# A change to a kernel

A Trainium2 kernel in raw Bass for eight cores. Each change is traced through the code before it is run; then its result is given, and at the end why.

## The inputs

From the reference program:

~~~python
D_MODEL = 1024
BATCH = 1
SEQ = 1024
DEPTH = 1
CHUNK = 64
LEFT_CHUNKS = 8
BAND = (LEFT_CHUNKS + 1) * CHUNK
REL_CLIP = 128
REL_TABLE = CHUNK + REL_CLIP
RWKV_HEAD_DIM = 64
RWKV_WIDTH = D_MODEL
RWKV_HEADS = RWKV_WIDTH // RWKV_HEAD_DIM
DECAY_LORA = 64
ICLR_LORA = 64
GATE_LORA = 160
RWKV_IN = 3 * RWKV_WIDTH + DECAY_LORA + ICLR_LORA + GATE_LORA
ATT_HEAD_DIM = 64
ATT_WIDTH = D_MODEL
ATT_HEADS = ATT_WIDTH // ATT_HEAD_DIM
IN_WIDTH = RWKV_IN + 3 * ATT_WIDTH + 2 * D_MODEL
MEM_TOKENS = 256
MEM_HEADS = 4
MEM_WIDTH = D_MODEL // 2
MEM_HEAD_DIM = MEM_WIDTH // MEM_HEADS
FFN_HIDDEN = ((8 * D_MODEL) // 3 + 255) // 256 * 256
NORM_EPS = 1e-6
GROUP_NORM_EPS = 64e-5
MASK_VALUE = -1e30
kernel_name = "hybrid_rwkv7_chunkattn_gated_block"
_drawn_inputs = setup_inputs
def setup_inputs(seed: int = 0) -> dict:
    key = jax.random.key(seed)
    ks = iter(jax.random.split(key, 48))
    def nrm(shape, scale):
        return jax.random.normal(next(ks), shape, jnp.float32) * scale
    def gain(width=D_MODEL):
        return 1.0 + nrm((DEPTH, width), 0.02)
    L = DEPTH
    return {
        "x": nrm((BATCH, SEQ, D_MODEL), 1.0),
        "mem": nrm((BATCH, MEM_TOKENS, D_MODEL), 1.0),
        "g_pre_mix": gain(),
        "g_post_mix": gain(),
        "w_in": nrm((L, D_MODEL, IN_WIDTH), D_MODEL ** -0.5),
        "shift_mix": jax.random.uniform(next(ks), (L, RWKV_IN), jnp.float32),
        "decay_base": jax.random.uniform(next(ks), (L, RWKV_WIDTH), jnp.float32, -6.0, -1.0),
        "decay_up": nrm((L, DECAY_LORA, RWKV_WIDTH), DECAY_LORA ** -0.5),
        "iclr_base": nrm((L, RWKV_WIDTH), 0.5),
        "iclr_up": nrm((L, ICLR_LORA, RWKV_WIDTH), ICLR_LORA ** -0.5),
        "gate_up": nrm((L, GATE_LORA, RWKV_WIDTH), GATE_LORA ** -0.5),
        "key_norm_scale": 0.85 + nrm((L, RWKV_WIDTH), 0.02),
        "key_iclr_scale": 1.0 + nrm((L, RWKV_WIDTH), 0.02),
        "bonus_scale": nrm((L, RWKV_HEADS, RWKV_HEAD_DIM), 0.1),
        "lnx_w": gain(RWKV_WIDTH),
        "lnx_b": nrm((L, RWKV_WIDTH), 0.02),
        "rel_bias": nrm((L, ATT_HEADS, REL_TABLE), 0.1),
        "w_branch_a": nrm((L, RWKV_WIDTH, D_MODEL), RWKV_WIDTH ** -0.5),
        "w_branch_b": nrm((L, ATT_WIDTH, D_MODEL), ATT_WIDTH ** -0.5),
        "w_out": nrm((L, D_MODEL, D_MODEL), D_MODEL ** -0.5),
        "g_pre_cross": gain(),
        "g_post_cross": gain(),
        "g_mem": gain(),
        "w_q_mem": nrm((L, D_MODEL, MEM_WIDTH), D_MODEL ** -0.5),
        "w_kv_mem": nrm((L, D_MODEL, 2 * MEM_WIDTH), D_MODEL ** -0.5),
        "w_o_mem": nrm((L, MEM_WIDTH, D_MODEL), MEM_WIDTH ** -0.5),
        "g_pre_ffn": gain(),
        "g_post_ffn": gain(),
        "w_ffn_in": nrm((L, D_MODEL, 2 * FFN_HIDDEN), D_MODEL ** -0.5),
        "w_ffn_out": nrm((L, FFN_HIDDEN, D_MODEL), FFN_HIDDEN ** -0.5),
    }
def setup_inputs(seed=0):
    import zlib
    import numpy as np
    out = dict(_drawn_inputs(seed))
    spreads = {}
    factors = {'g_post_mix': 3.771,
     'key_norm_scale': 3.572,
     'key_iclr_scale': 3.351,
     'lnx_w': 3.913,
     'lnx_b': 3.724,
     'rel_bias': 5.006,
     'g_pre_cross': 4.537,
     'g_post_cross': 12.656,
     'g_mem': 2.949,
     'g_pre_ffn': 3.923,
     'g_post_ffn': 26.455}
    for name, (base, spread) in spreads.items():
        noise = np.random.default_rng([zlib.crc32(name.encode()), seed]).standard_normal(out[name].shape)
        drawn = base * np.exp(spread * noise) if base else spread * noise
        out[name] = __import__('jax').numpy.asarray(drawn.astype(out[name].dtype))
    for name, factor in factors.items():
        out[name] = (out[name] * factor).astype(out[name].dtype)
    return out
~~~

## The kernel

This version passes the check below. Parts that the changes do not touch are left out, as marked.

~~~python
from contextlib import ExitStack
import numpy as np
import concourse.bass as bass
from concourse import mybir
F32 = mybir.dt.float32
F32R = mybir.dt.float32r
ALU = mybir.AluOpType
ACT = mybir.ActivationFunctionType
AX = mybir.AxisListType
P = 128
CORES = 8
D = 1024
SEQ = 1024
KT = D // P
NT = SEQ // P
HALF = 512
PAIRS = D // P
C = 64
NC = SEQ // C
OWN = SEQ - P
N = 64
# ... lines 22 to 25 left out
BAND = BANDT * P
# ... lines 27 to 30 left out
MEM = 256
MH = 4
FFN = 2816
FFT = FFN // P
FN = 352
EXP_HALF = 0.6065306597126334
EPS = 1e-6
GN_EPS = 64e-5
# ... lines 39 to 52 left out
Q_PRE = PAIRS * PP
# ... lines 54 to 59 left out
BLOCK_ORDER = [(name, i) for i in range(PAIRS) for name in PAIR_BLOCKS]
# ... lines 61 to 66 left out
RAWS, SPLITS = 2, 2
SQRT_SET, SIGMOID_SET, EXP_SET, SILU_SET = "sqrt_and_others", "sigmoid_and_others", "natural_log_exp_and_others", "silu_and_others"
# ... lines 69 to 89 left out
PLACES = {f"seq{n}": ["0"] for n in range(1, 15)}
# ... lines 91 to 107 left out
    scan, after = 1 <= i <= PAIRS, i >= 2
# ... lines 109 to 132 left out
    def sb(self, name, shape, dt=F32, ctx=None):
        return (ctx or self.ctx).enter_context(self.nc.sbuf_tensor(name, shape, dt))
    def sem(self, *names):
        found = [self.ctx.enter_context(self.nc.semaphore(n)) for n in names]
        return found if len(found) > 1 else found[0]
# ... lines 138 to 143 left out
        e.ident = e.consts[:, C_ID:C_ID + P]
# ... lines 145 to 148 left out
        e.sgate = e.sb("sig_gate", [P, 2, P])
        e.yb = e.sb("att_out", [P, PAIRS, P])
        e.sg = e.sb("gates", [P, 2, D])
        e.mem_k, e.mem_v = (e.sb(n, [P, SEQ]) for n in ("mem_k", "mem_v"))
        e.psum = ctx.enter_context(nc.psum_tensor("banks", [P, 8 * HALF], F32))
        e.ps = [e.psum[:, b * HALF:(b + 1) * HALF] for b in range(8)]
# ... lines 155 to 174 left out
        junk = e.sb("squares", [P, D], ctx=ctx)
        st = e.sb("stats", [P, 2, NT], ctx=ctx)
        ext = e.sb("ext", [2 * PAIRS, EXT], ctx=ctx)
        x_in = [e.sem(f"x_in{i}") for i in range(NT)]
        par_in, rel_in, squared, ms_made, sd_made, rs_made, x_normed, transposed, hi_made, lo_made, ext_made = e.sem(
            "par_in", "rel_in", "squared", "ms_made", "sd_made", "rs_made", "x_normed", "transposed", "hi_made", "lo_made", "ext_made")
        bank = lambda kt: e.ps[kt % 8]
        cols = lambda g: slice(g * HALF, (g + 1) * HALF)
# ... lines 183 to 268 left out
    done = sum(n for at, n in LEVELS_AT.items() if at < slot)
    return range(done, done + LEVELS_AT.get(slot, 0))
def mix_phase(e, mix):
    nc, d = e.nc, e.d
    sb = lambda name, shape, dt=F32: e.sb(name, shape, dt, mix)
# ... lines 274 to 296 left out
    st = sb("state", [P, 2, N])
    kT, vT, mask = (sb(n, [P, BAND]) for n in ("att_k", "att_v", "att_mask"))
    pr, bias = (sb(n, [P, 2, BAND]) for n in ("probs", "bias"))
    Bm = pr[:].rearrange("p j c -> p (j c)")[:, 0:SEQ].rearrange("p (t m) -> p t m", m=P)
    wide = lambda t: (t if isinstance(t, bass.AP) else t[:]).rearrange("p n k -> p (n k)")
    pT = [wide(T)[:, 0:BAND], wide(FA)[:, 0:BAND]]
    vtm = sb("att_v_tok", [P, BANDT, P])
    qT = sb("att_q", [P, P])
    top, less_top, sums, parts = (sb(n, [P, 2]) for n in ("att_max", "att_less_max", "att_sums", "att_parts"))
# ... lines 306 to 310 left out
    each = lambda ap, n: ap.rearrange("p (c t) -> p c t", t=1).broadcast_to([P, ap.shape[1], n])
# ... lines 312 to 345 left out
        for place in PLACES[name]:
            eng.wait_ge(filled[place], counts[place, name, i])
    def taken_out(eng, name, i):
        for place in PLACES[name]:
            eng.wait_ge(emptied[place], counts[place, name, i])
    def product_done(eng, name, i):
        place = PLACES[name][-1]
# ... lines 353 to 418 left out
        tt = nc.gpsimd.tensor_tensor
# ... lines 420 to 476 left out
    def _(pe):
        mm, tr = nc.tensor.matmul, nc.tensor.transpose
# ... lines 479 to 496 left out
        def step(name, i):
# ... lines 498 to 593 left out
            elif name in ("TV", "TB", "TQ", "TK"):
                src = {"TB": bt, "TK": kt_, "TQ": kq, "TV": vz}[name]
# ... lines 596 to 707 left out
    def _(act):
        go = nc.scalar.activation
# ... lines 710 to 726 left out
        def last_pair(name, i):
            part = int(name[-1]) if name[-1].isdigit() else 0
# ... lines 729 to 746 left out
        def scan(name, i):
            place = PLACES[name][0]
            filled_with(act, name, i)
            if name == "A":
                for q in range(BLK):
                    part = slice(q * B32, (q + 1) * B32)
# ... lines 753 to 769 left out
        def next_pair(name, i):
# ... lines 771 to 784 left out
            elif name in ("up0", "up1"):
                part = int(name[2])
# ... lines 787 to 847 left out
        def memory(name, i):
            part = int(name[-1]) if name[-1].isdigit() else 0
# ... lines 850 to 913 left out
    def _(vec):
        tt, ts, stt = nc.vector.tensor_tensor, nc.vector.tensor_scalar, nc.vector.scalar_tensor_tensor
        def shift(dst, mix_, name, i):
            src = two_of(name)
# ... lines 918 to 931 left out
        def last_pair(name, i):
            if name == "sc":
                vec.wait_ge(bias_masked, i)
                filled_with(vec, name, i)
                for j, place in ((0, U_), (1, "0")):
                    b = BANKS_OF[place][0]
                    nc.vector.tensor_tensor_reduce(out=pr[:, j], in0=e.psum[:, b * HALF:b * HALF + BAND], in1=bias[:, j], scale=1.0, scalar=-3e38, op0=ALU.add, op1=ALU.max,
                                                   accum_out=top[:, j:j + 1]).then_inc(emptied[place], 1)
# ... lines 940 to 968 left out
        def memory(name, i):
            part = int(name[-1]) if name[-1].isdigit() else 0
# ... lines 971 to 985 left out
        def levels(i, slot):
# ... lines 987 to 989 left out
            for s in cleared_at(slot):
                below, pairs = B32 - 1 - s, s // 2 + 1
                W = W_lane[:, 0:below * pairs].rearrange("p (i c) -> p i c", c=pairs)
                row = T_lane[:, s:s + 1, 0:pairs].broadcast_to([P, below, pairs])
# ... lines 994 to 997 left out
        def scan(name, i):
# ... lines 999 to 1007 left out
            elif name == "B":
                filled_with(vec, name, i)
                tt(Bs[:], by_chunk(two_of(name)), many(const(C_LOW, C), NB), ALU.mult).then_inc(emptied[T_], 1)
            elif name == "own":
                filled_with(vec, name, i)
                upto = const(C_UPEQ, C).rearrange("p (j a t) -> p j a t", j=1, a=1).broadcast_to([P, 2, 2, C])
                src = two_of(name).rearrange("p (j a t) -> p j a t", j=2, t=C)[:, :, 0:2]
                tt(own[:], src, upto, ALU.mult).then_inc(emptied[X_], 1)
# ... lines 1016 to 1026 left out
            elif name == "X32":
                filled_with(vec, name, i)
                ts(X32[:], by_chunk(two_of(name))[:, :, 0:B32], -1.0, None, ALU.mult).then_inc(emptied[T_], 1)
            elif name == "KE":
                filled_with(vec, name, i)
                taken_out(vec, "TK", i)
                tt(by_head(Km), by_head(Km), two_of(name).rearrange("p (j c k) -> p j c k", j=2, k=N), ALU.subtract).then_inc(emptied[X_], 1)
            elif name == "ownK":
                filled_with(vec, name, i)
                tt(Kr[:], own[:, :, 1], by_bank(two_of(name))[:, :, 0:C], ALU.subtract).then_inc(emptied[U_], 1)
            elif name == "ownQ":
                filled_with(vec, name, i)
                tt(Gr[:], by_bank(rt[:, (i - 1) % 2]), by_bank(two_of(name))[:, :, 0:C], ALU.subtract).then_inc(emptied[T_], 1)
            elif name == "QE":
                filled_with(vec, name, i)
                tt(GT[:].rearrange("p h c k -> p (h c) k"), many(const(C_EYE, N), NB), by_chunk(two_of(name)), ALU.subtract).then_inc(emptied[U_], 1)
            elif name == "H":
                filled_with(vec, name, i)
                scale = lam[:, (i - 1) % 3].rearrange("p (c h k) -> p h c k", h=2, k=1).broadcast_to([P, 2, NT, N])
                tt(H[:], two_of(name).rearrange("p (h c k) -> p h c k", h=2, k=N), scale, ALU.mult).then_inc(emptied[X_], 1)
        ts(om[:], e.par[:], -1.0, 1.0, ALU.mult, ALU.add).then_inc(om_made, 1)
# ... lines 1048 to 1076 left out
                if 1 <= i <= PAIRS:
                    levels(i, slot)
                for name in states[1:]:
                    state(name, i)
UNITS = [("wa", 8), ("wo", 8), ("cq", 4), ("co", 4)]
# ... lines 1082 to 1091 stand in the diff
    after = {}
    for k, u in enumerate(SPLIT_UNITS):
        if k >= SPLIT_RING:
            used = max([SPLIT_UNITS[k - SPLIT_RING]] + [w for w in WHOLE_UNITS if w <= u - RING])
            after.setdefault(used, []).append(k)
    return after
# ... lines 1098 to 1105 stand in the diff
        sb = lambda name, shape, dt=F32: e.sb(f"tail_{name}", shape, dt, ctx)
        ring = sb("w_ring", [P, RING, 2 * HALF])
# ... lines 1108 to 1137 stand in the diff
        width_of = lambda u: 2 * (FN if FFN_UNITS[0] <= u < FFN_UNITS[1] else HALF)
        def low_made(eng, k):
            eng.wait_ge(w_lo, k + 1)
        @block.sync
        def _(sp):
            def unit(u):
                if u >= RING:
                    if u - RING in WHOLE_UNITS:
                        sp.wait_ge(u_done, u - RING + 1)
                    else:
                        low_made(sp, SPLIT_UNITS.index(u - RING))
                f0, f1 = FFN_UNITS
                if f0 <= u < f1:
                    sp.dma_start(ring[:, u % RING, 0:2 * FN], d["ffn_units"][u - f0]).then_inc(u_in[u % RING], 16)
                else:
# ... lines 1153 to 1161 stand in the diff
            def unit(u, banks, lhs, width, kts, first, last_kt):
                to = e.ps[banks][:, 0:width]
                if u in WHOLE_UNITS:
                    pe.wait_ge(u_in[u % RING], 16 * (u // RING + 1))
                    for n, kt in enumerate(kts):
                        last = mm(to, lhs(kt), ring[:, u % RING, n * width:(n + 1) * width], start=kt == first, stop=kt == last_kt)
                else:
                    k = SPLIT_UNITS.index(u)
                    low_made(pe, k)
                    for n, kt in enumerate(kts):
                        hi, lo = lhs(kt)
                        w_high, w_low = (w[:, k % SPLIT_RING, n * width:(n + 1) * width] for w in (whi, wlo))
                        mm(to, hi, w_high, start=kt == first, stop=False)
# ... lines 1175 to 1186 stand in the diff
                        pe.wait_ge(ready, before + steps * (k // 4 + 1))
# ... lines 1188 to 1230 stand in the diff
                    pe.wait_ge(hidT_lo, n - 1)
                for k, t in enumerate(new_tiles(n)):
                    last = tr(e.ps[4 + n % 2][:, k * P:(k + 1) * P], hid[:, t * P:(t + 1) * P], e.ident)
                last.then_inc(hidT_mm, 1)
            for n in range(FFN // FN):
                if n >= 2:
                    pe.wait_ge(hid_made, n - 1)
# ... lines 1238 to 1252 stand in the diff
            def load_rows(rows, done):
                for n in rows:
                    act.dma_start(rowg[:, n % ROW_PLACES], bass.AP(tensor=d["g_rows"].tensor, offset=n * D, ap=[[0, P], [1, D]])).then_inc(done, 16)
            def split(k):
                u = SPLIT_UNITS[k]
                act.wait_ge(u_in[u % RING], 16 * (u // RING + 1))
# ... lines 1259 to 1343 stand in the diff
            def split(k):
                u = SPLIT_UNITS[k]
# ... lines 1346 to 1378 stand in the diff
            ts(gst[:, 0], gst[:, 0], -1.0 / N, None, ALU.mult).then_inc(gn, 1)
            gn_done("mean")
            tt(heads(y[:]), heads(y[:]), each(gst[:, 0], N), ALU.add).then_inc(gn, 1)
            gn_done("center")
# ... lines 1383 to 1442 stand in the diff
                vec.wait_ge(hidT_copied, n + 1)
# ... lines 1444 to 1466 stand in the diff
def units_of(w, width=HALF):
# ... lines 1468 to 1473 stand in the diff
    c[:, C_ID:C_ID + P] = r == t
    c[:, C_LOW:C_LOW + C] = t[:, :C] < r % C
    c[:, C_UPEQ:C_UPEQ + C] = r % C <= t[:, :C]
    c[:, C_EYE:C_EYE + N] = r % N == np.arange(N)[None, :]
# ... lines 1478 to 1481 left out
def inverse_start():
    row, pair = np.arange(B32)[:, None], np.arange(B32 // 2)[None, :]
    lanes = [row == 2 * pair + lane % B32 // NB for lane in range(P)]
    return np.stack(lanes).reshape(P, B32 * B32 // 2).astype(np.float32)
def attention_mask(core):
    row, col = np.arange(P)[:, None], np.arange(BAND)[None, :]
    seen = (col >= row // CH * CH) & (col < LEFT + (row // CH + 1) * CH) & (core * P + P - BAND + col >= 0)
    return np.where(seen, 0.0, MASKED).astype(np.float32)
def lay_out(i):
    a = {k: v[0] for k, v in i.items()}
    win = a["w_in"]
    cols = lambda s, n: win[:, s:s + n]
    base = 3 * D + 288
    r, k, v = (blocks_of(cols(n * D, D)) for n in range(3))
    aq, ak, av = (blocks_of(cols(base + n * D, D)) for n in range(3))
    lora = np.zeros((D, LORA_BLOCKS * P), win.dtype)
    lora[:, 0:288] = cols(3 * D, 288)
    by_name = {"k": k, "r": r, "v": v, "ak": ak, "av": av, "aq": aq}
# ... lines 1500 to 1506 stand in the diff
    gate_up[0], gate_up[1, :32] = a["gate_up"][:P], a["gate_up"][P:]
    lora_up = np.concatenate([a["decay_up"], a["iclr_up"]]).reshape(P, PAIRS, P).transpose(1, 0, 2)
    sm = a["shift_mix"]
    rows = np.stack([sm[0:D], sm[D:2 * D], sm[2 * D:3 * D], a["decay_base"], a["iclr_base"], a["key_norm_scale"], a["key_iclr_scale"], a["bonus_scale"].reshape(-1)])
# ... lines 1511 to 1538 left out
~~~

## The check

Each version is built for the chip and then run in the instruction-level simulator with its race detector on. The run must end, and the outputs must be finite and agree with the reference within bounds. A version can fail by a data race, a semaphore race, a deadlock, NaN or inf, wrong values, a read of memory that it has not written, or a refusal by the build. The simulator fills memory that was never written with NaN and refuses most reads of bytes that still belong to an earlier tile. The race detector takes semaphore waits and drains, with what follows from them, as order. Queue order serves between TensorE's matmuls and transposes, except in the row-tile case below; on another engine it does not order a compute instruction's write after an earlier compute instruction's read, whatever the distance. It also counts as data races, when nothing orders them, two engines on one PSUM bank and 32-partition quadrant, reads included; two matmuls from different row tiles of one tiling mode into one bank and quadrant; and two Pool instructions in which different Q7 cores both read or both write the same 16 partitions, the cores being counted from each operand's start partition. A wait on an engine's compute instruction covers its earlier compute instructions. Most reads of SBUF or PSUM bytes last written under another tensor's name are refused, padding included.

## Change 1, to the kernel above

~~~diff
--- before.py
+++ after.py
@@ -1082,10 +1082,11 @@
 UNITS += [(f"f{n}{s}", 4) for n in range(FFN // FN) for s in "gu"] + [("fd", FFT)]
 FIRST = {name: sum(k for _, k in UNITS[:n]) for n, (name, _) in enumerate(UNITS)}
 LAST = {name: FIRST[name] + k for name, k in UNITS}
+MIDDLE = {name: FIRST[name] + k // 2 for name, k in UNITS}
 N_UNITS = sum(k for _, k in UNITS)
 FFN_UNITS = (FIRST["f0g"], FIRST["fd"])
 RING, SPLIT_RING = 9, 4
-WHOLE = ("co",)
+WHOLE = ("cq", "co")
 SPLIT_UNITS = [u for name, k in UNITS if name not in WHOLE for u in range(FIRST[name], FIRST[name] + k)]
 WHOLE_UNITS = [u for name, k in UNITS if name in WHOLE for u in range(FIRST[name], FIRST[name] + k)]
 def splits_after():
@@ -1098,8 +1099,9 @@
 SPLITS_AFTER = splits_after()
 (ROW_LNW, ROW_LNB, ROW_POST_MIX, ROW_PRE_CROSS, ROW_POST_CROSS, ROW_PRE_FFN, ROW_POST_FFN) = range(7)
 GAIN_ROWS, ROW_PLACES = 7, 5
-NORM_ROWS = [n % ROW_PLACES for n in (ROW_POST_MIX, ROW_PRE_CROSS, ROW_POST_CROSS, ROW_PRE_FFN, ROW_POST_FFN)]
-GN_STEPS = ["sum", "mean", "center", "square", "var", "ms", "rs", "scale", "gain", "add"]
+GN_STEPS = ["sum", "mean", "center", "square", "var", "scale", "gain", "add"]
+(NORM_POST_MIX, NORM_PRE_CROSS, NORM_POST_CROSS, NORM_PRE_FFN, NORM_POST_FFN) = range(5)
+EARLY_DOWN = 4
 def tail_phase(e):
     nc, d = e.nc, e.d
     with ExitStack() as ctx:
@@ -1108,30 +1110,39 @@
         whi, wlo = (sb(n, [P, SPLIT_RING, 2 * HALF], F32R) for n in ("w_high", "w_low"))
         rowg = sb("gain_rows", [P, ROW_PLACES, D])
         x, tmp, mixed = (sb(n, [P, D]) for n in ("x_own", "scaled_rows", "merged"))
-        junk = tmp
+        both_gains, x_gained = sb("both_gains", [P, D]), sb("x_gained", [P, D])
         sg = e.sg
-        ahi, alo = (sb(n, [P, 2, KT, P], F32R) for n in ("act_high", "act_low"))
+        ahi, alo = (sb(n, [P, KT, P], F32R) for n in ("act_high", "act_low"))
+        hT = sb("cross_in_T", [P, KT, P])
         km, vm = e.mem_k[:].rearrange("p (h t) -> p h t", h=MH), e.mem_v[:].rearrange("p (t n) -> p t n", t=2)
-        q, qT, oT = sb("cross_q", [P, MH * P]), sb("cross_q_T", [P, MH, P]), sb("cross_out", [P, MH, P])
-        pr, pT = sb("cross_probs", [P, MH, MEM]), sb("cross_probs_T", [P, MH * 2, P])
+        qT, oT = sb("cross_q_T", [P, MH, P]), sb("cross_out", [P, MH, P])
+        pr, pT = sb("cross_probs", [P, MH, MEM]), sb("cross_probs_T", [P, MH, 2 * P])
         hid = sb("ffn_hidden", [P, FFN])
         gup = hid[:, 0:2 * D].rearrange("p (t d) -> p t d", t=2)
         hid_hi, hid_lo = (sb(n, [P, FFT, P], F32R) for n in ("ffn_hidden_high", "ffn_hidden_low"))
-        st, gst, sm = sb("stats", [P, 16]), sb("group_stats", [P, 4, 2 * PAIRS]), sb("cross_small", [P, 4, MH])
+        st, gst, sm = sb("norm_stats", [P, 5, 5]), sb("group_stats", [P, 4, 2 * PAIRS]), sb("cross_small", [P, 4, MH])
+        eps = sb("eps", [P, 2])
         u_in = [e.sem(f"u_in{s}") for s in range(RING)]
         w_hi, w_lo, bonus_made, y_gated, scaled_b = e.sem("u_high", "u_low", "bonus_made", "y_gated", "scaled_b")
         yT_lo, mT_lo, hT_lo, hidT_lo = e.sem("yT_low", "mT_low", "hT_low", "hidT_low")
         u_done, rows_in, rows_in2, rows_in3, gup_in, x_in, out_done = e.sem("u_done", "rows_in", "rows2_in", "rows3_in", "gup_in", "x_own_in", "out_done")
-        n_sq, n_ms, n_root, n_rs, n_scaled, x_made, xn_made = e.sem("n_sq", "n_ms", "n_root", "n_rs", "n_scaled", "residual_made", "xn_made")
-        gn, gn_root, gate_mm = e.sem("gn", "gn_root", "gate_mm")
+        eps_set, n_sq, x_made, hx_made, gains_made = e.sem("eps_set", "n_sq", "residual_made", "hx_made", "gains_made")
+        gained_rows, gained_u, out_made, final_gained = e.sem("gained_rows", "gained_u", "out_made", "final_gained")
+        gn, gn_ln, gn_root, gate_mm = e.sem("gn", "gn_ln", "gn_root", "gate_mm")
         yT_mm, yT_copied, merged, mT_mm, mT_copied, hT_mm, hT_copied = e.sem("yT_mm", "yT_copied", "merges", "mT_mm", "mT_copied", "hT_mm", "hT_copied")
-        q_copied, qT_mm, qT_copied, s_mm, s_max, s_exp, s_norm, pT_mm, pT_copied, o_mm, o_copied = e.sem(
-            "q_copied", "qT_mm", "qT_copied", "s_mm", "s_max", "s_exp", "s_norm", "pT_mm", "pT_copied", "o_mm", "o_copied")
+        cT_mm, q_mm, qT_copied, s_mm, s_max, s_exp, s_norm, pT_mm, pT_copied, o_mm, o_copied, s_sums = e.sem(
+            "cT_mm", "q_mm", "qT_copied", "s_mm", "s_max", "s_exp", "s_norm", "pT_mm", "pT_copied", "o_mm", "o_copied", "s_sums")
+        cT_copied = e.sem("cT_copied0", "cT_copied1")
         silu, hid_made, hidT_mm, hidT_copied = e.sem("silu_made", "hid_made", "hidT_mm", "hidT_copied")
         span = lambda b, n: e.psum[:, b * HALF:b * HALF + n]
         wide = lambda t: (t if isinstance(t, bass.AP) else t[:]).rearrange("p k t -> p (k t)")
         heads = lambda ap: ap.rearrange("p (h n) -> p h n", n=N)
         each = lambda ap, n: ap.rearrange("p (c t) -> p c t", t=1).broadcast_to([P, ap.shape[1], n])
+        half = lambda h: slice(h * HALF, (h + 1) * HALF)
+        gain_row = lambda n: rowg[:, n % ROW_PLACES]
+        s_bank, q_bank, pT_bank = (6, 7, 3, 2), (4, 5, 4, 5), (0, 1, 4, 5)
+        stat = lambda n, what: st[:, n, what:what + 1]
+        (SUM0, SUM1, BIAS, LOG, RS) = range(5)
         tiles_after = [(n + 1) * FN // P for n in range(FFN // FN)]
         new_tiles = lambda n: range(tiles_after[n - 1] if n else 0, tiles_after[n])
         block = ctx.enter_context(nc.Block())
@@ -1153,9 +1164,10 @@
                     sp.dma_start(ring[:, u % RING], d["units"][u if u < f0 else u - (f1 - f0)]).then_inc(u_in[u % RING], 16)
             for u in range(N_UNITS):
                 unit(u)
-            sp.wait_ge(x_made, 3)
-            sp.dma_start(e.out, x[:]).then_inc(out_done, 16)
-            sp.wait_ge(out_done, 16)
+            for h in range(2):
+                sp.wait_ge(out_made, h + 1)
+                sp.dma_start(e.out[:, half(h)], x[:, half(h)]).then_inc(out_done, 16)
+            sp.wait_ge(out_done, 32)
         @block.tensor
         def _(pe):
             mm, tr = nc.tensor.matmul, nc.tensor.transpose
@@ -1175,12 +1187,14 @@
                         mm(to, lo, w_high, start=False, stop=False)
                         last = mm(to, hi, w_low, start=False, stop=kt == last_kt)
                 last.then_inc(u_done, 1)
+            def gemm_unit(name, n, bank, lhs, kts):
+                side, k = divmod(n, kts // 2)
+                unit(FIRST[name] + n, bank + side, lhs, HALF, (2 * k, 2 * k + 1), 0, kts - 1)
             def gemm(name, bank, lhs, kts, ready=None, before=0):
-                for n in range(LAST[name] - FIRST[name]):
-                    k = n // 2
-                    if ready and n % 4 == 0:
-                        pe.wait_ge(ready, before + n // 4 + 1)
-                    unit(FIRST[name] + n, bank + n % 2, lhs, HALF, (2 * k, 2 * k + 1), 0, kts - 1)
+                for n in range(kts):
+                    if ready and n < kts // 2 and n % 2 == 0:
+                        pe.wait_ge(ready, before + n // 2 + 1)
+                    gemm_unit(name, n, bank, lhs, kts)
             def transposed(src, ready, before, done, steps=1):
                 for k in range(KT):
                     if k % 4 == 0:
@@ -1188,43 +1202,62 @@
                     last = tr(span(0, D)[:, k * P:(k + 1) * P], src[:, k * P:(k + 1) * P], e.ident)
                     if k % 4 == 3:
                         last.then_inc(done, 1)
-            place = lambda n: lambda kt: (ahi[:, n, kt], alo[:, n, kt])
+            place = lambda kt: (ahi[:, kt], alo[:, kt])
             pe.wait_ge(gup_in, 16)
             for h in range(2):
-                cols = slice(h * HALF, (h + 1) * HALF)
-                mm(e.ps[h], e.sgate[:, 0], gup[:, 0, cols], start=True, stop=False)
-                last = mm(e.ps[h], e.sgate[0:32, 1], gup[0:32, 1, cols], start=False, stop=True)
+                mm(e.ps[h], e.sgate[:, 0], gup[:, 0, half(h)], start=True, stop=False)
+                last = mm(e.ps[h], e.sgate[0:32, 1], gup[0:32, 1, half(h)], start=False, stop=True)
             last.then_inc(gate_mm, 1)
             transposed(e.y_tok, y_gated, 0, yT_mm)
-            gemm("wa", 2, place(0), KT, yT_lo)
+            gemm("wa", 2, place, KT, yT_lo)
             transposed(mixed, merged, 0, mT_mm, 2)
-            gemm("wo", 2, place(0), KT, mT_lo)
-            transposed(tmp, xn_made, 0, hT_mm)
-            for n in range(4):
-                if n % 2 == 0:
-                    pe.wait_ge(hT_lo, n // 2 + 1)
-                unit(FIRST["cq"] + n, 4, place(1), HALF, (2 * n, 2 * n + 1), 0, KT - 1)
-            pe.wait_ge(q_copied, 1)
+            gemm("wo", 2, place, KT, mT_lo)
+            transposed(tmp, hx_made, 0, cT_mm)
+            def queries(h):
+                if h >= 2:
+                    pe.wait_ge(qT_copied, h - 1)
+                for kt in range(KT):
+                    u = FIRST["cq"] + kt // 2
+                    if h == 0 and kt % 2 == 0:
+                        pe.wait_ge(u_in[u % RING], 16 * (u // RING + 1))
+                    if h == 0 and kt % 4 == 0:
+                        pe.wait_ge(cT_copied[kt // 4], 1)
+                    last = mm(e.ps[q_bank[h]][:, 0:P], ring[:, u % RING, kt % 2 * HALF + h * P:kt % 2 * HALF + (h + 1) * P], hT[:, kt], start=kt == 0, stop=kt == KT - 1)
+                    if h == MH - 1 and kt % 2 == 1:
+                        last.then_inc(u_done, 1)
+                if h < MH - 1:
+                    last.then_inc(q_mm, 1)
+            def scores(h):
+                pe.wait_ge(qT_copied, h + 1)
+                if h == 2:
+                    pe.wait_ge(x_made, 1)
+                mm(e.ps[s_bank[h]][:, 0:MEM], qT[:, h], km[:, h], start=True, stop=True).then_inc(s_mm, 1)
+            def probs_T(h):
+                pe.wait_ge(s_norm, h + 1)
+                for t in range(2):
+                    last = tr(e.ps[pT_bank[h]][:, t * P:(t + 1) * P], pr[:, h, t * P:(t + 1) * P], e.ident)
+                last.then_inc(pT_mm, 1)
+            def attended(h):
+                pe.wait_ge(pT_copied, h + 1)
+                for t in range(2):
+                    last = mm(e.ps[6 + h // 2][:, h % 2 * P:(h % 2 + 1) * P], vm[:, t, h * P:(h + 1) * P], pT[:, h, t * P:(t + 1) * P], start=t == 0, stop=t == 1, skip_group_check=True)
+                last.then_inc(o_mm, 1)
+            queries(0)
+            queries(1)
             for h in range(MH):
-                last = tr(e.ps[5][:, h * P:(h + 1) * P], q[:, h * P:(h + 1) * P], e.ident)
-            last.then_inc(qT_mm, 1)
-            pe.wait_ge(qT_copied, 1)
+                scores(h)
+                if h + 2 < MH:
+                    queries(h + 2)
+            probs_T(0)
+            probs_T(1)
             for h in range(MH):
-                last = mm(span(6, 2 * HALF)[:, h * MEM:(h + 1) * MEM], qT[:, h], km[:, h], start=True, stop=True, skip_group_check=True)
-            last.then_inc(s_mm, 1)
-            pe.wait_ge(s_norm, 2)
-            for h in range(MH):
-                for t in range(2):
-                    last = tr(span(0, 2 * HALF)[:, (2 * h + t) * P:(2 * h + t + 1) * P], pr[:, h, t * P:(t + 1) * P], e.ident)
-            last.then_inc(pT_mm, 1)
-            pe.wait_ge(pT_copied, 1)
-            for h in range(MH):
-                for t in range(2):
-                    last = mm(e.ps[2][:, h * P:(h + 1) * P], vm[:, t, h * P:(h + 1) * P], pT[:, 2 * h + t], start=t == 0, stop=t == 1, skip_group_check=True)
-            last.then_inc(o_mm, 1)
-            pe.wait_ge(o_copied, 1)
-            gemm("co", 4, lambda kt: oT[:, kt], MH)
-            transposed(tmp, xn_made, 2, hT_mm)
+                attended(h)
+                if h + 2 < MH:
+                    probs_T(h + 2)
+            for n in range(MH):
+                pe.wait_ge(o_copied, 1 + n % 2)
+                gemm_unit("co", n, 4, lambda kt: oT[:, kt], MH)
+            transposed(tmp, hx_made, 2, hT_mm)
             def hidden_T(n):
                 pe.wait_ge(hid_made, n + 1)
                 if n >= 2:
@@ -1238,15 +1271,16 @@
                 for s, b in (("g", n % 2 * 2), ("u", n % 2 * 2 + 1)):
                     for k in range(4):
                         if n == 0 and s == "g" and k % 2 == 0:
-                            pe.wait_ge(hT_lo, 3 + k // 2)
-                        unit(FIRST[f"f{n}{s}"] + k, b, place(0), FN, (2 * k, 2 * k + 1), 0, KT - 1)
+                            pe.wait_ge(hT_lo, 1 + k // 2)
+                        unit(FIRST[f"f{n}{s}"] + k, b, place, FN, (2 * k, 2 * k + 1), 0, KT - 1)
                 if n:
                     hidden_T(n - 1)
-            hidden_T(FFN // FN - 1)
             for n in range(FFT):
-                k = n // 2
-                pe.wait_ge(hidT_lo, min(m for m in range(FFN // FN) if tiles_after[m] >= 2 * k + 2) + 1)
-                unit(FIRST["fd"] + n, 6 + n % 2, lambda kt: (hid_hi[:, kt], hid_lo[:, kt]), HALF, (2 * k, 2 * k + 1), 0, FFT - 1)
+                if n == EARLY_DOWN:
+                    hidden_T(FFN // FN - 1)
+                if n < FFT // 2:
+                    pe.wait_ge(hidT_lo, min(m for m in range(FFN // FN) if tiles_after[m] >= 2 * n + 2) + 1)
+                gemm_unit("fd", n, 6, lambda kt: (hid_hi[:, kt], hid_lo[:, kt]), FFT)
         @block.scalar
         def _(act):
             go = nc.scalar.activation
@@ -1259,85 +1293,84 @@
                 if k >= SPLIT_RING:
                     act.wait_ge(u_done, SPLIT_UNITS[k - SPLIT_RING] + 1)
                 go(whi[:, k % SPLIT_RING, 0:width_of(u)], ring[:, u % RING, 0:width_of(u)], ACT.Copy).then_inc(w_hi, 1)
-            def used(name):
-                for u in range(FIRST[name], LAST[name]):
+            def used(name, units=None):
+                for u in range(FIRST[name], LAST[name]) if units is None else [FIRST[name] + n for n in units]:
                     for k in SPLITS_AFTER.get(u, ()):
                         split(k)
-            def high_of(n, src, ready, before, done):
+            def high_of(src, ready, before, done):
                 for h in range(2):
-                    cols = slice(h * HALF, (h + 1) * HALF)
                     act.wait_ge(ready, before + h + 1)
-                    go(wide(ahi[:, n])[:, cols], src[:, cols], ACT.Copy).then_inc(done, 1)
-            def root(n):
-                act.wait_ge(n_ms, n + 1)
-                go(st[:, 5 + n:6 + n], st[:, n:n + 1], ACT.Sqrt).then_inc(n_root, 1)
-            def squares_of(n, src):
-                if n:
-                    act.wait_ge(n_sq, n)
-                go(junk[:], src, ACT.Square, accum_out=st[:, n:n + 1]).then_inc(n_sq, 1)
+                    go(wide(ahi)[:, half(h)], src[:, half(h)], ACT.Copy).then_inc(done, 1)
+            def factor(n, sums, bias):
+                act.wait_ge(n_sq, 4 * n + 2)
+                go(stat(n, LOG), sums, ACT.Ln, scale=1.0 / D, bias=bias).then_inc(n_sq, 1)
+                act.wait_ge(n_sq, 4 * n + 3)
+                go(stat(n, RS), stat(n, LOG), ACT.Exp, scale=-0.5).then_inc(n_sq, 1)
+            def factor_of_product(n, name, bank):
+                act.wait_ge(u_done, MIDDLE[name])
+                go(mixed[:, half(0)], span(bank, HALF), ACT.Square, accum_out=stat(n, SUM0)).then_inc(n_sq, 1)
+                act.wait_ge(n_sq, 4 * n + 1)
+                go(stat(n, BIAS), stat(n, SUM0), ACT.Identity, scale=1.0 / D, bias=eps[:, 0:1])
+                act.wait_ge(u_done, LAST[name])
+                go(mixed[:, half(1)], span(bank + 1, HALF), ACT.Square, accum_out=stat(n, SUM1)).then_inc(n_sq, 1)
+                factor(n, stat(n, SUM1), stat(n, BIAS))
+            def factor_of_residual(n):
+                act.wait_ge(x_made, n // 2 + 1)
+                go(mixed[:], x[:], ACT.Square, accum_out=stat(n, SUM1)).then_inc(n_sq, 2)
+                factor(n, stat(n, SUM1), eps[:, 0:1])
             act.dma_start(gup[:], d["gate_up2"]).then_inc(gup_in, 16)
             load_rows((ROW_LNB, ROW_LNW), rows_in)
-            nc.scalar.preload_act_table_set(SQRT_SET)
-            act.wait_ge(gn, GN_STEPS.index("ms") + 1)
-            go(gst[:, 2], gst[:, 1], ACT.Sqrt).then_inc(gn_root, 1)
+            nc.scalar.preload_act_table_set(EXP_SET)
+            act.wait_ge(eps_set, 2)
+            act.wait_ge(gn, GN_STEPS.index("var") + 1)
+            go(gst[:, 2], gst[:, 1], ACT.Ln, scale=1.0 / N, bias=eps[:, 1:2]).then_inc(gn_ln, 1)
+            act.wait_ge(gn_ln, 1)
+            go(gst[:, 3], gst[:, 2], ACT.Exp, scale=-0.5).then_inc(gn_root, 1)
             for k in range(SPLIT_RING):
                 split(k)
             act.dma_start(x[:], d["x_win"][OWN:, :]).then_inc(x_in, 16)
             load_rows((ROW_POST_MIX, ROW_PRE_CROSS, ROW_POST_CROSS), rows_in2)
-            high_of(0, span(0, D), yT_mm, 0, yT_copied)
+            high_of(span(0, D), yT_mm, 0, yT_copied)
             used("wa")
             act.wait_ge(y_gated, 2)
             load_rows(range(ROW_PLACES, GAIN_ROWS), rows_in3)
             act.wait_ge(u_done, LAST["wa"])
-            high_of(0, span(0, D), mT_mm, 0, mT_copied)
+            high_of(span(0, D), mT_mm, 0, mT_copied)
             used("wo")
-            act.wait_ge(u_done, LAST["wo"])
-            squares_of(0, span(2, D))
-            root(0)
-            act.wait_ge(x_made, 1)
-            squares_of(1, x[:])
-            root(1)
-            high_of(1, span(0, D), hT_mm, 0, hT_copied)
-            nc.scalar.preload_act_table_set(EXP_SET)
+            act.wait_ge(mT_mm, 2)
+            factor_of_product(NORM_POST_MIX, "wo", 2)
+            act.wait_ge(cT_mm, 1)
+            go(wide(hT)[:, half(0)], span(0, HALF), ACT.Copy).then_inc(cT_copied[0], 1)
+            factor_of_residual(NORM_PRE_CROSS)
+            for h in range(MH):
+                act.wait_ge(s_max, 2 * h + 2)
+                go(pr[:, h], e.ps[s_bank[h]][:, 0:MEM], ACT.Exp, scale=stat(NORM_PRE_CROSS, RS), bias=sm[:, 1, h:h + 1], accum_out=sm[:, 2, h:h + 1]).then_inc(s_exp, 1)
+            for h in range(MH):
+                act.wait_ge(pT_mm, h + 1)
+                go(pT[:, h], e.ps[pT_bank[h]][:, 0:2 * P], ACT.Copy).then_inc(pT_copied, 1)
             used("cq")
-            act.wait_ge(u_done, LAST["cq"])
-            go(q[:], e.ps[4], ACT.Copy, scale=float(P) ** -0.5).then_inc(q_copied, 1)
-            act.wait_ge(qT_mm, 1)
-            go(wide(qT), e.ps[5], ACT.Copy).then_inc(qT_copied, 1)
-            act.wait_ge(s_max, 2)
-            for h in range(MH):
-                go(pr[:, h], span(6, D)[:, h * MEM:(h + 1) * MEM], ACT.Exp, bias=sm[:, 1, h:h + 1], accum_out=sm[:, 2, h:h + 1]).then_inc(s_exp, 1)
-            act.wait_ge(pT_mm, 1)
-            go(wide(pT), span(0, D), ACT.Copy).then_inc(pT_copied, 1)
-            act.wait_ge(o_mm, 1)
-            go(wide(oT), e.ps[2], ACT.Copy).then_inc(o_copied, 1)
-            nc.scalar.preload_act_table_set(SQRT_SET)
+            factor_of_product(NORM_POST_CROSS, "co", 4)
+            high_of(span(0, D), hT_mm, 0, hT_copied)
             used("co")
-            act.wait_ge(u_done, LAST["co"])
-            squares_of(2, span(4, D))
-            root(2)
-            act.wait_ge(x_made, 2)
-            squares_of(3, x[:])
-            root(3)
+            used("f0g", (0,))
+            factor_of_residual(NORM_PRE_FFN)
             nc.scalar.preload_act_table_set(SILU_SET)
-            high_of(0, span(0, D), hT_mm, 2, hT_copied)
             def hidden_T(n):
                 of = new_tiles(n)
                 act.wait_ge(hidT_mm, n + 1)
                 go(hid_hi[:, of[0]:of[-1] + 1].rearrange("p k t -> p (k t)"), span(4 + n % 2, len(of) * P), ACT.Copy).then_inc(hidT_copied, 1)
             for n in range(FFN // FN):
-                used(f"f{n}g")
+                used(f"f{n}g", None if n else range(1, 4))
                 act.wait_ge(u_done, LAST[f"f{n}g"])
-                go(hid[:, n * FN:(n + 1) * FN], span(n % 2 * 2, FN), ACT.Silu).then_inc(silu, 1)
+                go(hid[:, n * FN:(n + 1) * FN], span(n % 2 * 2, FN), ACT.Silu, scale=stat(NORM_PRE_FFN, RS)).then_inc(silu, 1)
                 used(f"f{n}u")
                 if n:
                     hidden_T(n - 1)
+            nc.scalar.preload_act_table_set(EXP_SET)
+            used("fd", range(EARLY_DOWN - 2))
             hidden_T(FFN // FN - 1)
-            nc.scalar.preload_act_table_set(SQRT_SET)
-            used("fd")
-            act.wait_ge(u_done, LAST["fd"])
-            squares_of(4, span(6, D))
-            root(4)
+            used("fd", range(EARLY_DOWN - 2, FFT))
+            factor_of_product(NORM_POST_FFN, "fd", 6)
         @block.vector
         def _(vec):
             tt, ts, stt = nc.vector.tensor_tensor, nc.vector.tensor_scalar, nc.vector.scalar_tensor_tensor
@@ -1346,33 +1379,32 @@
                 part = slice(0, width_of(u))
                 vec.wait_ge(w_hi, k + 1)
                 tt(wlo[:, k % SPLIT_RING, part], ring[:, u % RING, part], whi[:, k % SPLIT_RING, part].bitcast(F32), ALU.subtract).then_inc(w_lo, 1)
-            def used(name, n=None):
-                for u in range(FIRST[name], LAST[name]) if n is None else [FIRST[name] + n]:
+            def used(name, units=None):
+                for u in range(FIRST[name], LAST[name]) if units is None else [FIRST[name] + n for n in units]:
                     for k in SPLITS_AFTER.get(u, ()):
                         split(k)
-            def low_of(n, src, high, before, done):
+            def low_of(src, high, before, done):
                 for h in range(2):
-                    cols = slice(h * HALF, (h + 1) * HALF)
                     vec.wait_ge(high, before + h + 1)
-                    tt(wide(alo[:, n])[:, cols], src[:, cols], wide(ahi[:, n])[:, cols].bitcast(F32), ALU.subtract).then_inc(done, 1)
-            def norm_scale(n):
-                vec.wait_ge(n_sq, n + 1)
-                ts(st[:, n:n + 1], st[:, n:n + 1], 1.0 / D, EPS, ALU.mult, ALU.add).then_inc(n_ms, 1)
-                vec.wait_ge(n_root, n + 1)
-                nc.vector.reciprocal(st[:, n:n + 1], st[:, 5 + n:6 + n]).then_inc(n_rs, 1)
-                vec.wait_ge(n_rs, n + 1)
-            def add_normed(n, src):
-                norm_scale(n)
-                stt(out=tmp[:], in0=src, scalar=st[:, n:n + 1], in1=rowg[:, NORM_ROWS[n]], op0=ALU.mult, op1=ALU.mult).then_inc(n_scaled, 1)
-                vec.wait_ge(n_scaled, n // 2 + 1)
-                tt(x[:], x[:], tmp[:], ALU.add).then_inc(x_made, 1)
-            def normed(n):
-                norm_scale(n)
+                    tt(wide(alo)[:, half(h)], src[:, half(h)], wide(ahi)[:, half(h)].bitcast(F32), ALU.subtract).then_inc(done, 1)
+            def next_input(n, bank):
                 for h in range(2):
-                    cols = slice(h * HALF, (h + 1) * HALF)
-                    stt(out=tmp[:, cols], in0=x[:, cols], scalar=st[:, n:n + 1], in1=rowg[:, NORM_ROWS[n], cols], op0=ALU.mult, op1=ALU.mult).then_inc(xn_made, 1)
+                    vec.wait_ge(n_sq, 4 * n + 1 + h)
+                    if h == 0:
+                        vec.wait_ge(gains_made, n + 2)
+                    tt(tmp[:, half(h)], span(bank + h, HALF), both_gains[:, half(h)], ALU.mult).then_inc(gained_rows, 1)
+                vec.wait_ge(n_sq, 4 * n + 4)
+                for h in range(2):
+                    vec.wait_ge(gained_rows, n + h + 1)
+                    stt(out=tmp[:, half(h)], in0=tmp[:, half(h)], scalar=stat(n, RS), in1=x_gained[:, half(h)], op0=ALU.mult, op1=ALU.add).then_inc(hx_made, 1)
+            def residual(n, bank, row):
+                tt(mixed[:], span(bank, D), gain_row(row), ALU.mult).then_inc(gained_u, 1)
+                vec.wait_ge(gained_u, n // 2 + 1)
+                stt(out=x[:], in0=mixed[:], scalar=stat(n, RS), in1=x[:], op0=ALU.mult, op1=ALU.add).then_inc(x_made, 1)
             def gn_done(name):
                 vec.wait_ge(gn, GN_STEPS.index(name) + 1)
+            nc.vector.memset(eps[:, 0:1], EPS).then_inc(eps_set, 1)
+            nc.vector.memset(eps[:, 1:2], GN_EPS).then_inc(eps_set, 1)
             y = e.y_tok
             nc.vector.reduce_sum(gst[:, 0], heads(y[:]), AX.X).then_inc(gn, 1)
             gn_done("sum")
@@ -1383,60 +1415,73 @@
             tt(tmp[:], y[:], y[:], ALU.mult).then_inc(gn, 1)
             gn_done("square")
             nc.vector.reduce_sum(gst[:, 1], heads(tmp[:]), AX.X).then_inc(gn, 1)
-            gn_done("var")
-            ts(gst[:, 1], gst[:, 1], 1.0 / N, GN_EPS, ALU.mult, ALU.add).then_inc(gn, 1)
             vec.wait_ge(gn_root, 1)
-            nc.vector.reciprocal(gst[:, 3], gst[:, 2]).then_inc(gn, 1)
-            gn_done("rs")
             tt(heads(y[:]), heads(y[:]), each(gst[:, 3], N), ALU.mult).then_inc(gn, 1)
             vec.wait_ge(rows_in, 16 * 2)
             gn_done("scale")
-            tt(y[:], y[:], rowg[:, ROW_LNW], ALU.mult).then_inc(gn, 1)
+            tt(y[:], y[:], gain_row(ROW_LNW), ALU.mult).then_inc(gn, 1)
             vec.wait_ge(bonus_made, 2)
             gn_done("gain")
             tt(y[:], y[:], mixed[:], ALU.add).then_inc(gn, 1)
             vec.wait_ge(gate_mm, 1)
-            vec.wait_ge(gn, len(GN_STEPS))
+            gn_done("add")
             for h in range(2):
-                cols = slice(h * HALF, (h + 1) * HALF)
-                tt(y[:, cols], span(h, HALF), y[:, cols], ALU.mult).then_inc(y_gated, 1)
+                tt(y[:, half(h)], span(h, HALF), y[:, half(h)], ALU.mult).then_inc(y_gated, 1)
             for k in range(SPLIT_RING):
                 split(k)
-            low_of(0, span(0, D), yT_copied, 0, yT_lo)
+            low_of(span(0, D), yT_copied, 0, yT_lo)
             for h in range(2):
-                cols = slice(h * HALF, (h + 1) * HALF)
-                tt(sg[:, 1, cols], span(4 + h, HALF), sg[:, 1, cols], ALU.mult).then_inc(scaled_b, 1)
+                tt(sg[:, 1, half(h)], span(4 + h, HALF), sg[:, 1, half(h)], ALU.mult).then_inc(scaled_b, 1)
             used("wa")
-            vec.wait_ge(u_done, LAST["wa"])
-            vec.wait_ge(scaled_b, 2)
             for h in range(2):
-                cols = slice(h * HALF, (h + 1) * HALF)
-                tt(mixed[:, cols], span(2 + h, HALF), sg[:, 0, cols], ALU.mult).then_inc(merged, 1)
+                vec.wait_ge(u_done, (MIDDLE, LAST)[h]["wa"])
+                vec.wait_ge(scaled_b, h + 1)
+                tt(mixed[:, half(h)], span(2 + h, HALF), sg[:, 0, half(h)], ALU.mult).then_inc(merged, 1)
                 vec.wait_ge(merged, 2 * h + 1)
-                tt(mixed[:, cols], mixed[:, cols], sg[:, 1, cols], ALU.add).then_inc(merged, 1)
-            low_of(0, span(0, D), mT_copied, 0, mT_lo)
+                tt(mixed[:, half(h)], mixed[:, half(h)], sg[:, 1, half(h)], ALU.add).then_inc(merged, 1)
+            low_of(span(0, D), mT_copied, 0, mT_lo)
             used("wo")
-            vec.wait_ge(x_in, 16)
-            vec.wait_ge(rows_in2, 16 * 3)
-            add_normed(0, span(2, D))
-            vec.wait_ge(x_made, 1)
-            normed(1)
-            low_of(1, span(0, D), hT_copied, 0, hT_lo)
+            next_input(NORM_POST_MIX, 2)
+            vec.wait_ge(cT_mm, 2)
+            nc.vector.tensor_copy(wide(hT)[:, half(1)], span(1, HALF)).then_inc(cT_copied[1], 1)
+            residual(NORM_POST_MIX, 2, ROW_POST_MIX)
+            def query(h):
+                if h < MH - 1:
+                    vec.wait_ge(q_mm, h + 1)
+                else:
+                    vec.wait_ge(u_done, LAST["cq"])
+                ts(qT[:, h], e.ps[q_bank[h]][:, 0:P], float(P) ** -0.5, None, ALU.mult).then_inc(qT_copied, 1)
+            def largest(h):
+                vec.wait_ge(s_mm, h + 1)
+                nc.vector.reduce_max(sm[:, 0, h:h + 1], e.ps[s_bank[h]][:, 0:MEM], AX.X).then_inc(s_max, 1)
+                vec.wait_ge(s_max, 2 * h + 1)
+                vec.wait_ge(n_sq, 4 * NORM_PRE_CROSS + 4)
+                ts(sm[:, 1, h:h + 1], sm[:, 0, h:h + 1], stat(NORM_PRE_CROSS, RS), -1.0, ALU.mult, ALU.mult).then_inc(s_max, 1)
+            def probabilities(h):
+                vec.wait_ge(s_exp, h + 1)
+                nc.vector.reciprocal(sm[:, 3, h:h + 1], sm[:, 2, h:h + 1]).then_inc(s_sums, 1)
+                vec.wait_ge(s_sums, h + 1)
+                ts(pr[:, h], pr[:, h], sm[:, 3, h:h + 1], None, ALU.mult).then_inc(s_norm, 1)
+            query(0)
+            query(1)
+            largest(0)
+            query(2)
+            largest(1)
+            query(3)
+            largest(2)
+            probabilities(0)
+            largest(3)
+            for h in range(1, MH):
+                probabilities(h)
+            for g in range(2):
+                vec.wait_ge(o_mm, 2 * g + 2)
+                nc.vector.tensor_copy(wide(oT[:, 2 * g:2 * g + 2]), e.ps[6 + g][:, 0:2 * P]).then_inc(o_copied, 1)
             used("cq")
-            vec.wait_ge(s_mm, 1)
-            nc.vector.reduce_max(sm[:, 0], span(6, D).rearrange("p (h m) -> p h m", m=MEM), AX.X).then_inc(s_max, 1)
-            vec.wait_ge(s_max, 1)
-            ts(sm[:, 1], sm[:, 0], -1.0, None, ALU.mult).then_inc(s_max, 1)
-            vec.wait_ge(s_exp, MH)
-            nc.vector.reciprocal(sm[:, 3], sm[:, 2]).then_inc(s_norm, 1)
-            vec.wait_ge(s_norm, 1)
-            tt(pr[:], pr[:], each(sm[:, 3], MEM), ALU.mult).then_inc(s_norm, 1)
+            next_input(NORM_POST_CROSS, 4)
+            low_of(span(0, D), hT_copied, 0, hT_lo)
             used("co")
-            vec.wait_ge(rows_in3, 16 * 2)
-            add_normed(2, span(4, D))
-            vec.wait_ge(x_made, 2)
-            normed(3)
-            low_of(0, span(0, D), hT_copied, 2, hT_lo)
+            used("f0g", (0,))
+            residual(NORM_POST_CROSS, 4, ROW_POST_CROSS)
             def hidden_T(n):
                 of = new_tiles(n)
                 part = lambda t: t[:, of[0]:of[-1] + 1].rearrange("p k t -> p (k t)")
@@ -1444,23 +1489,39 @@
                 tt(part(hid_lo), span(4 + n % 2, len(of) * P), part(hid_hi).bitcast(F32), ALU.subtract).then_inc(hidT_lo, 1)
             for n in range(FFN // FN):
                 part = hid[:, n * FN:(n + 1) * FN]
-                used(f"f{n}g")
+                used(f"f{n}g", None if n else range(1, 4))
                 used(f"f{n}u")
                 if n:
                     hidden_T(n - 1)
                 vec.wait_ge(silu, n + 1)
                 vec.wait_ge(u_done, LAST[f"f{n}u"])
-                tt(part, span(n % 2 * 2 + 1, FN), part, ALU.mult).then_inc(hid_made, 1)
+                stt(out=part, in0=span(n % 2 * 2 + 1, FN), scalar=stat(NORM_PRE_FFN, RS), in1=part, op0=ALU.mult, op1=ALU.mult).then_inc(hid_made, 1)
+            used("fd", range(EARLY_DOWN - 2))
             hidden_T(FFN // FN - 1)
-            used("fd")
-            add_normed(4, span(6, D))
+            used("fd", range(EARLY_DOWN - 2, FFT))
+            for h in range(2):
+                vec.wait_ge(n_sq, 4 * NORM_POST_FFN + 1 + h)
+                tt(tmp[:, half(h)], span(6 + h, HALF), gain_row(ROW_POST_FFN)[:, half(h)], ALU.mult).then_inc(final_gained, 1)
+            vec.wait_ge(n_sq, 4 * NORM_POST_FFN + 4)
+            for h in range(2):
+                vec.wait_ge(final_gained, h + 1)
+                stt(out=x[:, half(h)], in0=tmp[:, half(h)], scalar=stat(NORM_POST_FFN, RS), in1=x[:, half(h)], op0=ALU.mult, op1=ALU.add).then_inc(out_made, 1)
         @block.gpsimd
         def _(pool):
             tt = nc.gpsimd.tensor_tensor
             tt(heads(mixed[:]), heads(e.v_own[:]), each(e.bonus[:], N), ALU.mult).then_inc(bonus_made, 1)
             pool.wait_ge(rows_in, 16 * 2)
             pool.wait_ge(bonus_made, 1)
-            tt(mixed[:], mixed[:], rowg[:, ROW_LNB], ALU.add).then_inc(bonus_made, 1)
+            tt(mixed[:], mixed[:], gain_row(ROW_LNB), ALU.add).then_inc(bonus_made, 1)
+            pool.wait_ge(rows_in2, 16 * 3)
+            tt(both_gains[:], gain_row(ROW_POST_MIX), gain_row(ROW_PRE_CROSS), ALU.mult).then_inc(gains_made, 1)
+            pool.wait_ge(x_in, 16)
+            tt(x_gained[:], x[:], gain_row(ROW_PRE_CROSS), ALU.mult).then_inc(gains_made, 1)
+            pool.wait_ge(hx_made, 2)
+            pool.wait_ge(rows_in3, 16 * 2)
+            tt(both_gains[:], gain_row(ROW_POST_CROSS), gain_row(ROW_PRE_FFN), ALU.mult).then_inc(gains_made, 1)
+            pool.wait_ge(x_made, 1)
+            tt(x_gained[:], x[:], gain_row(ROW_PRE_FFN), ALU.mult).then_inc(gains_made, 1)
 def blocks_of(w):
     k, n = w.shape
     return w.reshape(k // P, P, n // P, P).transpose(2, 1, 0, 3)
@@ -1468,6 +1529,8 @@
     k, n = w.shape
     u = w.reshape(k // (2 * P), 2, P, n // width, width).transpose(0, 3, 2, 1, 4)
     return u.reshape(-1, P, 2 * width)
+def by_side(w):
+    return np.concatenate([units_of(w[:, n:n + HALF]) for n in range(0, w.shape[1], HALF)])
 def constants():
     c = np.zeros((P, C_N), np.float32)
     r, t = np.arange(P)[:, None], np.arange(P)[None, :]
@@ -1500,7 +1563,7 @@
     pairs = np.stack([by_name[n] for n in PAIR_BLOCKS], 1).reshape(-1, P, KT, P)
     w_ffn, w_kv = a["w_ffn_in"], a["w_kv_mem"]
     mix_units = [units_of(cols(base + 3 * D, D)), units_of(cols(base + 4 * D, D)), units_of(a["w_branch_b"])]
-    units = [units_of(a["w_branch_a"]), units_of(a["w_out"]), units_of(a["w_q_mem"]), units_of(a["w_o_mem"]), units_of(a["w_ffn_out"])]
+    units = [by_side(a["w_branch_a"]), by_side(a["w_out"]), units_of(a["w_q_mem"]), by_side(a["w_o_mem"]), by_side(a["w_ffn_out"])]
     ffn = np.stack([w_ffn[:, :FFN].reshape(D, FFN // FN, FN), w_ffn[:, FFN:].reshape(D, FFN // FN, FN)], 2).reshape(D, 2 * FFN)
     ffn_units = units_of(ffn, FN).reshape(KT // 2, 2 * FFN // FN, P, 2 * FN).transpose(1, 0, 2, 3).reshape(-1, P, 2 * FN)
     gate_up = np.zeros((2, P, D), win.dtype)
~~~

### Trace

1. Diff inventory.
 - Constants: MIDDLE, WHOLE adds "cq", GN_STEPS shrinks to 8, NORM_* indices, EARLY_DOWN = 4.
 - Buffers: both_gains, x_gained, hT and eps are new, q goes, and ahi/alo become single. st is [P,5,5].
 - Semaphores: n_sq now counts ACT's Square, Ln and Exp steps; hx_made, gains_made, gained_*, q_mm, cT_* and out_made are new.
 - SP: output in two halves.
 - PE: side-major gemm, queries, scores, probs_T and attended per head, fd begun before the last hidden_T.
 - ACT: Ln/Exp roots. DVE: next_input and residual. Pool: gain products. Host: by_side.

2. Space. both_gains and x_gained add 8192 bytes, the halved ahi/alo return 8192, hT adds 4096 and q returns 2048, so growth is about 2 KiB. Part of the e-level total is left out. Net semaphores are +6; that total is not printed either.

3. Side-major weights. `divmod(n, kts // 2)`: wa n=0 gives side 0, kt 0,1; n=3 gives kt 6,7; n=4 gives side 1, kt 0,1; n=7 gives kt 6,7. by_side stores the column-half-0 units first, matching. fd: kts=22, n=10 gives kt 20,21 and n=11 is side 1. MIDDLE fd is FIRST+11. co: n=0,1 is side 0, and o_copied waits 1, 2 match the two oT copies. Ready waits at n=0,2 are 1 and 2, and kt 4 first appears at n=2. Consistent.

4. Group norm. gn reaches 5 at "var"; ACT waits 5 and eps_set 2, and Ln then Exp are separated by gn_ln. DVE waits gn_root, then counts scale 6, gain 7, add 8. Values: exp(-0.5 ln(sum/64+eps)), correct.

5. n_sq. Product norm: 1+1+1+1; residual norm: 2+1+1. For n=0 the values are 1..4, n=1 ends at 8, n=2 at 12, n=3 at 16, n=4 at 20. `go(stat(n, BIAS), ...)` has no increment. Is the Ln read of it ordered? Ln waits 4n+2, posted by the later Square on ACT, and that wait covers the earlier Identity.

6. next_input(0,2). DVE reads bank 2 after n_sq 1 (ACT has left it), bank 3 after 2. gains_made 2 covers rows_in2 and x_in through Pool. tmp: the old reader was the variance reduction, closed by gn_root. The second call writes tmp after `vec.wait_ge(cT_mm, 2)`. Pool rewrites both_gains after hx_made 2 and x_gained after x_made 1. In residual(2) DVE rewrites x only after gains_made 4 and n_sq 12, so both the Pool and ACT reads of x are finished.

7. mixed as Square scratch. ACT waits mT_mm 2 before half 0 is overwritten. residual(0) writes it after n_sq 4; ACT's next write follows x_made 1; residual(2) follows n_sq 12; PRE_FFN follows x_made 2. Closed.

8. Single ahi/alo. Before mT, ACT waits u_done LAST wa = 8. The hT copy follows LAST wo = 16. DVE's alo write for hT follows LAST cq = 20. DVE's own earlier reads of ahi are behind yT_lo and mT_lo, which PE waited on. No overlap.

9. Queries. h=0 waits each u_in and cT_copied[0], [1]; banks are 4,5,4,5, and h=2 waits qT_copied 1, h=3 waits 2. u_done rises only at h=3: 17..20. DVE query(3) waits 20. PE order is q0 q1 s0 q2 s1 q3 s2 s3; DVE is query 0, 1, largest 0, query 2, largest 1, query 3, largest 2, probabilities 0, largest 3. Each wait is met by an earlier item on the other side, so there is no cycle.

10. Scores use banks 6,7,3,2. scores(2) waits x_made 1, past every ACT and DVE read of 2 and 3. ACT's Exp waits s_max 2h+2, after DVE has read the bank. RS is safe there because DVE waited n_sq 8 before that increment. attended(0) reuses bank 6 after s_norm 1 or more, and attended(2) reuses bank 7 after s_norm 4. Head 1's start clears only bits, and head 0's group is already complete. pT banks 4,5 follow qT_copied 4, and co follows pT_copied 4. All clean.

11. Splits. SPLIT_UNITS is 0..15 and 24..109. k=16 (u=24) falls after 12; k=17,18,19 after 16,17,18; k=20 (u=28) after 24. ACT runs k=20 after its hT copies, so unit 24 can finish. DVE then performs low 20 before residual(2), and ACT waits x_made 2. SP's DMA of u=25 waits u_done 17. No deadlock.

12. fd. Units 88..91 need splits made after 84..87. n=3 needs tiles 8, hidT_lo 3. ACT and DVE take splits for 92 and 93, then hidden_T(7), which PE issues before n=4; hid_made 8 and hidT_lo 6 are earlier. Output halves wait out_made 1, 2 and out_done 32. Progress holds.

13. FFN factor. `go(hid..., ACT.Silu, scale=stat(NORM_PRE_FFN, RS))` reads what ACT's Exp wrote with n_sq 16. Is there a wait? ACT then waits only u_in, u_done up to 28 and x-independent items; units 24..27 use k=16..19, split before that Exp. So no semaphore chain carries the write to Silu 0. Between them stand a SILU_SET table load and three split Copies of 704 elements (k=21..23). The Trainium skill reports a stale accumulator-to-scale read on ScalarE for consecutive operations, removed by a semaphore or, in the DVE measurements, one intervening operation; it gives a drain as part of a table-set switch. The check's stated queue-order exclusion names a write after an earlier read, and this is a read after a write. It stays the open risk. DVE's use of RS is covered by the silu wait.

14. Algebra. tmp = pre·(x + rs·post·u), the norm factor enters the softmax through scale and -RS·max, and enters the FFN through Silu scale and the stt scalar. RS is positive, so the row maximum stays valid. Ln, Exp, Square and Identity run before SILU_SET, and EXP_SET is restored before POST_FFN.

15. Operands. Each stt has at most one PSUM tensor, and all SBUF inputs start at partition 0. Pool touches only SBUF. `then_inc(n_sq, 2)` is an unusual increment: the Trainium skill describes compute increments of 1, and whether the builder objects is not shown.

16. Weighing. Counts, banks and values close. The riskiest access is Silu 0 reading RS with no semaphore, separated by a table switch with its drain and three ACT operations. If the detector ignores those it is a data race. The more likely forecast is that the version passes.

Verdict before the run: it passes the check (chance of passing: 66 in 100).

### Result

The version failed with a data race.

~~~text
RaceCondition: Single-core race (core 0)
READ(tail_norm_stats) without proper synchronization with prior op WRITE(tail_norm_stats) which is Activation instruction #552, but this READ is only synchronized with Activation instructions through #551.
Prior Instruction I-10893 : ACT Activation wait:S[n_sq]>=15 out=[dt.float32@tail_norm_stats_set+19:[[25, 128], [1, 1]]] in=[dt.float32@tail_norm_stats_set+18:[[25, 128], [1, 1]], 0, -0.5, 0] func=ActivationFunctionType.Exp  update:S[n_sq]++1
Current Instruction I-10905 : ACT Activation wait:S[u_done]>=28 out=[dt.float32@tail_ffn_hidden_set:[[2816, 128], [1, 352]]] in=[dt.float32@banks_set:[[4096, 128], [1, 352]], 0, dt.float32@tail_norm_stats_set+19:[[25, 128], [1, 1]], 0] func=ActivationFunctionType.Silu  update:S[silu_made]++1
~~~

## Trying a fix

Step 13 found it: Exp #552 writes `tail_norm_stats` at +19 and posts `n_sq` 16, while the first Silu waits only `u_done` 28, reaching #551. `scale=stat(NORM_PRE_FFN, RS)` set it off. ACT must wait 16; the printed sibling readers are already covered.

~~~diff
--- before.py
+++ after.py
@@ -1355,4 +1355,5 @@
             used("f0g", (0,))
             factor_of_residual(NORM_PRE_FFN)
+            act.wait_ge(n_sq, 4 * NORM_PRE_FFN + 4)
             nc.scalar.preload_act_table_set(SILU_SET)
             def hidden_T(n):
~~~

The wait for 4 * 3 + 4 = 16 is met by the Exp already issued, so it cannot deadlock, and every later Silu follows it. DVE's `stt` reads stay behind `silu`. The next `n_sq` increments come from ACT's own POST_FFN squares, issued after the wait. No space or total changes. The remaining risk is a fault after Silu 0 that this stop hid, such as in the early fd units or the final halves; their counts close when traced. Chance of passing: 90 in 100.

The patched version passed the check.

The run confirms that the wait for `n_sq` 16 orders the Exp before each Silu and that no later fault was hidden; the patched version was not run on a chip. The patch cures the fault. The same wait directly before the first Silu would also serve. "reaching #551" credits `u_done` 28, but the Exp's own wait for 15 does that.

## Why change 1 failed

The check takes waits and drains as order and grants queue order to TensorE alone, so ScalarE's read after its own write needs a wait or an explicit drain. Before the change DVE made the factor and applied it itself, behind `vec.wait_ge(n_rs, n + 1)`.

The Trainium skill (the VectorE page on the DRAIN) measures a stale ScalarE accumulator output used as the next `scale`; with a table load and three copies between, harm on a chip is unclear.

The trace in hindsight. The forecast was wrong, though step 13 named the exact pair. The error was in weighing it. Step 13 set the table load and three copies against the race, and treated the queue-order exclusion for a write after an earlier read as if it might leave a read after a write free.

DVE does cover the Exp before the first Silu, through `vec.wait_ge(w_hi, k + 1)` for k=21, but PE takes that split's `w_lo` only for unit 29, so `u_done` 28 does not carry it back to ACT. That settled the race before the run. The forecast leaned on the table set's drain counting for the check, which nothing printed supported.

Step 10 closed the softmax scale correctly: DVE waits for `n_sq` 8 before the second `s_max` increment, and ACT waits for `s_max`. Step 16 ranked an access with no ordering line below a pass.

To carry over. When a ScalarE instruction reads what an earlier ScalarE instruction wrote, a `scale` operand included, look before the read for an explicit drain between the two, or for a wait that covers the writer, either directly, through a later compute instruction of the same engine, or through another engine's chain. Intervening copies and a table-set switch did not count as order for this checker.
